# A change to a kernel

A Trainium2 kernel in raw Bass. Each change is traced through the code before it is run; then its result is given, and at the end why.

## The inputs

From the reference program:

~~~python
D_MODEL = 1024
BATCH = 1
SEQ = 512
DEPTH = 4
N_MIXERS = 3
N_ATTN_LAYERS = (DEPTH + 2) // 3
N_CONV_LAYERS = (DEPTH + 1) // 3
N_POOL_LAYERS = DEPTH // 3
N_HEADS = 8
HEAD_DIM = D_MODEL // N_HEADS // 2
ROT_DIM = HEAD_DIM // 4
ROPE_THETA = 500000.0
Q_BLOCK = 128
LAMBDA_STD = 0.1
CONV_WIDTH = 31
POOL_WINDOWS = (2, 4, 8, 16)
N_POOL_GROUPS = len(POOL_WINDOWS)
POOL_GROUP = D_MODEL // N_POOL_GROUPS
D_FF = int(math.ceil(8 * D_MODEL / 3 / 256) * 256)
ALPHA = float((2 * DEPTH) ** 0.25)
BETA = float((8 * DEPTH) ** -0.25)
LN_EPS = 1e-5
kernel_name = 'hybrid_diffattn_conformer_pool_deepnorm'
_drawn_inputs = setup_inputs
def setup_inputs(seed: int = 0) -> dict:
    key = jax.random.key(seed)
    ks = jax.random.split(key, 24)
    D = D_MODEL
    f32 = jnp.float32
    nrm = lambda k, shape, s: jax.random.normal(k, shape, f32) * s
    return {
        'x': nrm(ks[0], (BATCH, SEQ, D), 1.0),
        'attn_wqkv': nrm(ks[1], (N_ATTN_LAYERS, D, 3 * D), D ** -0.5),
        'attn_wo': nrm(ks[2], (N_ATTN_LAYERS, D, D), BETA * D ** -0.5),
        'attn_lambda': nrm(ks[3], (N_ATTN_LAYERS, 4, HEAD_DIM), LAMBDA_STD),
        'attn_subln_g': 1.0 + nrm(ks[4], (N_ATTN_LAYERS, 2 * HEAD_DIM), 0.02),
        'conv_pw1_w': nrm(ks[5], (N_CONV_LAYERS, D, 2 * D), D ** -0.5),
        'conv_pw1_b': nrm(ks[6], (N_CONV_LAYERS, 2 * D), 0.02),
        'conv_dw_w': nrm(ks[7], (N_CONV_LAYERS, CONV_WIDTH, D), CONV_WIDTH ** -0.5),
        'conv_dw_b': nrm(ks[8], (N_CONV_LAYERS, D), 0.02),
        'conv_ln_g': 1.0 + nrm(ks[9], (N_CONV_LAYERS, D), 0.02),
        'conv_ln_b': nrm(ks[10], (N_CONV_LAYERS, D), 0.02),
        'conv_pw2_w': nrm(ks[11], (N_CONV_LAYERS, D, D), BETA * D ** -0.5),
        'conv_pw2_b': nrm(ks[12], (N_CONV_LAYERS, D), 0.02),
        'pool_w': nrm(ks[13], (N_POOL_LAYERS, N_POOL_GROUPS, POOL_GROUP, POOL_GROUP), BETA * POOL_GROUP ** -0.5),
        'pool_b': nrm(ks[14], (N_POOL_LAYERS, D), 0.02),
        'pool_scale': 1.0 + nrm(ks[15], (N_POOL_LAYERS, D), 0.1),
        'ffn_w13': nrm(ks[16], (DEPTH, D, 2 * D_FF), D ** -0.5),
        'ffn_w2': nrm(ks[17], (DEPTH, D_FF, D), BETA * D_FF ** -0.5),
        'ln1_g': 1.0 + nrm(ks[18], (DEPTH, D), 0.02),
        'ln1_b': nrm(ks[19], (DEPTH, D), 0.02),
        'ln2_g': 1.0 + nrm(ks[20], (DEPTH, D), 0.02),
        'ln2_b': nrm(ks[21], (DEPTH, D), 0.02),
    }
def setup_inputs(seed=0):
    import zlib
    import numpy as np
    out = dict(_drawn_inputs(seed))
    spreads = {}
    factors = {'attn_lambda': 5.94,
     'attn_subln_g': 22.256,
     'conv_pw1_b': 8.0,
     'conv_dw_b': 8.0,
     'conv_ln_g': 24.937,
     'conv_ln_b': 23.495,
     'conv_pw2_b': 4.548,
     'pool_b': 4.57,
     'pool_scale': 3.584}
    for name, (base, spread) in spreads.items():
        noise = np.random.default_rng([zlib.crc32(name.encode()), seed]).standard_normal(out[name].shape)
        drawn = base * np.exp(spread * noise) if base else spread * noise
        out[name] = __import__('jax').numpy.asarray(drawn.astype(out[name].dtype))
    for name, factor in factors.items():
        out[name] = (out[name] * factor).astype(out[name].dtype)
    return out
~~~

## The kernel

This version passes the check below. Parts that the changes do not touch are left out, as marked.

~~~python
import math
from contextlib import ExitStack
import numpy as np
import concourse.bass as bass
from concourse import mybir
D, SEQ, DEPTH = 1024, 512, 4
P = 128
KD = D // P
TB = SEQ // P
BANK = 512
HEADS, HD = 8, 64
ROT = HD // 4
CONV_W = 31
PAD = CONV_W - 1
WINDOWS = (2, 4, 8, 16)
DFF = int(math.ceil(8 * D / 3 / 256) * 256)
FC = DFF // P
ALPHA = float((2 * DEPTH) ** 0.25)
EPS = 1e-5
RING = 4
LEAD = 2
TAIL = 4
ORDER = (2, 3, 0, 1)
UNIT = 8 * P
IN_ORDER = (0, 1, 2, 3)
PE_TAPS = (8, 8, 9, 9, 9, 9, 9, 9)
DIAGS = 16
MIXER = ("attention", "convolution", "pooling")
UNITS = {"attention": (("v", KD), ("qk", 2 * HEADS), ("wo", KD)),
         "convolution": (("pw1", 2 * KD), ("pw2", KD)),
         "pooling": ()}
def lambda_init(i):
    return 0.8 - 0.6 * math.exp(-0.3 * i)
def tap_starts(stream):
    starts = [0]
    for c in range(stream, KD, 2):
        starts.append(starts[-1] + CONV_W - PE_TAPS[c])
    return starts
def order_of(n):
    around_pooling = n // 2 < DEPTH and (MIXER[n // 2 % 3] == "pooling" and n % 2 == 0
                                         or n % 2 == 1 and n // 2 + 1 < DEPTH and MIXER[(n // 2 + 1) % 3] == "pooling")
    return IN_ORDER if around_pooling else ORDER
def to_pooling(b):
    return b % 2 == 0 and 0 < b < 2 * DEPTH and MIXER[b // 2 % 3] == "pooling"
def turned_before(b):
    return sum(TB for k in range(b) if not to_pooling(k))
def first_units():
    at, n = {}, 0
    for i in range(DEPTH):
        for stage, count in UNITS[MIXER[i % 3]] + (("up", 2 * FC), ("down", FC)):
            at[i, stage] = n
            n += count
    return at, n
AHEAD = 2
AHEAD_STAGES = ("v", "pw1", "up")
def ahead_starts():
    at, _ = first_units()
    return sorted(n for (i, stage), n in at.items() if stage in AHEAD_STAGES)
def ahead_place(u):
    for n, start in enumerate(ahead_starts()):
        if start <= u < start + AHEAD:
            return n, u - start
    return None
def ring_number(u):
    return u - AHEAD * sum(start <= u for start in ahead_starts())
def slot_user_before(u):
    place = ahead_place(u)
    if place:
        return ahead_starts()[place[0] - 1] + place[1] if place[0] else None
    for before in range(u - RING, -1, -1):
        if not ahead_place(before) and ring_number(before) == ring_number(u) - RING:
            return before
    return None
def up_bank(i, stage):
    return 4 if order_of(2 * i + (stage == "up") - 1) == ORDER else 0
def first_half(b):
    return slice(2 * P, SEQ) if order_of(b - 1) == ORDER else slice(0, 2 * P)
def second_half(b):
    return slice(0, 2 * P) if order_of(b - 1) == ORDER else slice(2 * P, SEQ)
def column_layout():
    at, n = {}, 0
    for j in range((DEPTH + 2) // 3):
        at["subln_g", j] = n
        n += 1
    for j in range((DEPTH + 1) // 3):
        for name, count in (("pw1_b", 2 * KD), ("dw_b", KD), ("dw_w", CONV_W * KD)):
            at[name, j] = n
            n += count
    return at, n
C_IDENT, C_MASK, C_COS, C_SIN = 0, P, 2 * P, 2 * P + SEQ
C_ALL = C_SIN + SEQ
GROUPS = len(WINDOWS)
EDGE = max(WINDOWS)
B_FIRST, B_EDGE = GROUPS * P, 2 * GROUPS * P
B_ALL = B_EDGE + GROUPS * EDGE
def build(nc, x, wqkv, wo, lam, pw1, cln_g, cln_b, pw2, pw2_b, pool_w, pool_b, pool_s, w13, w2, g1, b1, g2, b2,
          columns, constants, bands, out):
    f32, f32r, bf16 = mybir.dt.float32, mybir.dt.float32r, mybir.dt.bfloat16
    ALU, ACT, AX = mybir.AluOpType, mybir.ActivationFunctionType, mybir.AxisListType
# ... lines 100 to 102 left out
    def sb(name, shape, dt=f32):
        return ctx.enter_context(nc.sbuf_tensor(name, shape, dt))
    def sem(name):
        return ctx.enter_context(nc.semaphore(name))
# ... lines 107 to 114 left out
    xT_lo = sb("xT_lo", [P, KD, SEQ], f32r)
    hid = sb("hid", [P, FC * SEQ])
    raw = sb("raw", [P, RING, UNIT])
    w_hi = sb("w_hi", [P, RING, UNIT], f32r)
# ... lines 119 to 125 left out
    cst = sb("cst", [P, C_ALL])
    ident = cst[:, C_IDENT:C_IDENT + P]
    ident_b = sb("ident_b", [P, P], bf16)
    mask_b = sb("mask_b", [P, P], bf16)
# ... lines 130 to 135 left out
    var_eps = sb("var_eps", [P, 2])
    rstd = sb("rstd", [P, 2])
    row_sum = sb("row_sum", [P, 2])
    neg_mean = sb("neg_mean", [P, 2])
    sq_sum = sb("sq_sum", [P, 2])
    neg_half = sb("neg_half", [P, TB])
    neg_max = sb("neg_max", [P, 2, 2])
    den = sb("den", [P, 2, 2])
    rden = sb("rden", [P, 2, 2])
    eps_den = sb("eps_den", [P, 2, TB])
    o_sq = sb("o_sq", [P, TB])
    coef = sb("coef", [P, 2])
    o_nat = sb("o_nat", [P, TB, P])
    o_ms = sb("o_ms", [P, TB])
    o_rstd = sb("o_rstd", [P, TB])
    v_nat = hid[:, 0:TB * D].rearrange("p (t n) -> p t n", t=TB)
    oT0 = TB * D
    qk0 = oT0 + KD * SEQ
    qkT = hid[:, qk0:qk0 + 4 * SEQ].rearrange("p (r s n) -> p r s n", r=2, s=2)
    glu = hid[:, 0:KD * (PAD + SEQ)]
    dw0 = KD * (PAD + SEQ)
    diag = prob.rearrange("p a b n -> p (a b n)").rearrange("p (s n) -> p s n", n=P)
    z_nat = hid[:, 0:TB * D].rearrange("p (t n) -> p t n", t=TB)
    cln_g_rows, cln_b_rows = mix_gb[:, 0, :], hid[:, dw0 + KD * SEQ:dw0 + KD * SEQ + D]
    warm = sb("warm", [P, 1])
    pT = hid[:, 0:KD * SEQ].rearrange("p (k n) -> p k n", n=SEQ)
    pool_wt = prob.rearrange("p a b n -> p a (b n)")
    band = diff.rearrange("p a n -> p (a n)")
    band_edge = diffT[:, 0, 0:GROUPS * EDGE]
    ps = ctx.enter_context(nc.psum_tensor("ps", [P, 8, BANK], f32))
    T_BANK, S_BANK = 3, 4
    def o_bank(j):
        return 0 if j == HEADS - 1 else 2
    raw_loaded = [sem(f"raw_loaded{r}") for r in range(RING)]
    x_loaded, col_loaded, cst_loaded, lam_loaded = sem("x_loaded"), sem("col_loaded"), sem("cst_loaded"), sem("lam_loaded")
    ln_loaded, mix_loaded, stored = sem("ln_loaded"), sem("mix_loaded"), sem("stored")
    w_hi_done, w_lo_done, w_used = sem("w_hi_done"), sem("w_lo_done"), sem("w_used")
    a_hi_done, a_lo_done = sem("a_hi_done"), sem("a_lo_done")
    gate_done, gated = sem("gate_done"), sem("gated")
    y_ready, var_ready, rstd_ready, x_new = sem("y_ready"), sem("var_ready"), sem("rstd_ready"), sem("x_new")
    xT_ready, xT_hi_done, xT_lo_done = sem("xT_ready"), sem("xT_hi_done"), sem("xT_lo_done")
# ... lines 177 to 191 left out
    rope_lanes = [(n + half_rot) % ROT if n < ROT else n for n in range(32)]
    diag_done, diag_used = sem("diag_done"), sem("diag_used")
    chain_step = [sem("chain_step0"), sem("chain_step1")]
    conv_ready, cvar_done, crstd_done, ccentred, cnormed, swished, cback, chi_done, clo_done = (
        sem("conv_ready"), sem("cvar_done"), sem("crstd_done"), sem("ccentred"), sem("cnormed"), sem("swished"),
        sem("cback"), sem("chi_done"), sem("clo_done"))
    dve_step = sem("dve_step")
    def gated_before(i, stage):
        n = 0
        for j in range(i):
            n += FC + (KD if MIXER[j % 3] == "convolution" else 0)
        return n + (KD if stage == "up" and MIXER[i % 3] == "convolution" else 0)
    def chunks_before(i, stage):
        n = 0
        for j in range(i + 1):
            if j == i and stage != "down":
                return n
            if MIXER[j % 3] == "attention":
                n += KD
            if j < i:
                n += FC
        return n
    def weight_hi(u):
        place = ahead_place(u)
        return f_hi[:, place[1], :] if place else w_hi[:, ring_number(u) % RING, :]
    def weight_lo(u):
        place = ahead_place(u)
        return f_lo[:, place[1], :] if place else w_lo[:, ring_number(u) % RING, :]
    def loaded(u):
        return 16 * (u // RING + 1)
    def next_unit(i, half):
        if half == 0:
            return unit0[i, "up"]
        first = UNITS[MIXER[(i + 1) % 3]]
        return unit0[i + 1, first[0][0] if first else "up"]
    block = ctx.enter_context(nc.Block())
    @block.sync
    def _(sp):
        def load(u, src, i=None):
            r = u % RING
            step = 0 if i is None else i * RING
            if u >= RING:
                sp.wait_ge(w_hi_done, step + (u - RING + 1))
                sp.wait_ge(w_lo_done, step + (u - RING + 1))
            sp.dma_start(raw[:, r, :] if len(src.shape) == 2 else raw[:, r, :].rearrange("p (k n) -> p k n", n=src.shape[2]),
                         src).then_inc(raw_loaded[r], 16)
        def by_rows(w, c):
            return w[bass.ds(c * P, P), 0:D] if not isinstance(c, int) else w[c * P:(c + 1) * P, 0:D]
        def by_columns(w, c):
            v = w.rearrange("(k p) n -> p k n", p=P)
            return v[:, :, bass.ds(c, P)]
        def load_rows(w, u0, n):
            k = n % RING
            for c in range(k):
                load(u0 + c, by_rows(w, c))
            if n >= RING:
                with sp.Fori(0, n // RING) as i:
                    for c in range(RING):
                        load(u0 + k + c, by_rows(w, i * RING + (k + c)), i)
        def load_pairs(w, u0, n, first, second):
            for c in range(2):
                load(u0 + 2 * c, by_columns(w, first + c * P))
                load(u0 + 2 * c + 1, by_columns(w, second + c * P))
            with sp.Fori(0, n // 2 - 1) as i:
                for c in range(2):
                    for s, start in enumerate((first, second)):
                        load(u0 + RING + 2 * c + s, by_columns(w, i * (2 * P) + (start + (2 + c) * P)), i)
        for t in ORDER:
            sp.dma_start(x_nat[:, t, :], x[t * P:(t + 1) * P, :]).then_inc(x_loaded, 16)
        sp.dma_start(cst[:, :], constants).then_inc(cst_loaded, 16)
# ... lines 262 to 279 left out
    def _(pool):
# ... lines 281 to 287 left out
        for i in range(DEPTH):
            mixer = MIXER[i % 3]
            for half, (g, b) in enumerate(((g1, b1), (g2, b2))):
# ... lines 291 to 324 left out
                if half == 0 and mixer == "convolution":
                    pool.wait_ge(mix_loaded, 16)
                    pool.dma_start(cln_g_rows, cln_g[i // 3:i // 3 + 1, :].to_broadcast([P, D])).then_inc(mix_loaded, 16)
                    pool.dma_start(cln_b_rows, cln_b[i // 3:i // 3 + 1, :].to_broadcast([P, D])).then_inc(mix_loaded, 16)
                    pool.wait_ge(xT_ready, TB * (n + 1))
                    for t in ORDER:
# ... lines 331 to 343 left out
    def _(act):
        def split_w(u, i=None, scale=RING):
            r = u % RING
            step = 0 if i is None else i * scale
            turns = 0 if i is None else i * (16 * (scale // RING))
            act.wait_ge(raw_loaded[r], turns + loaded(u))
            if slot_user_before(u) is not None:
                act.wait_ge(w_used, step + (slot_user_before(u) + 1))
            nc.scalar.activation(weight_hi(u), raw[:, r, :], ACT.Copy).then_inc(w_hi_done, 1)
        def split_a(src, slot):
            nc.scalar.activation(a_hi[:, slot, :], src, ACT.Copy).then_inc(a_hi_done, 1)
        def transposed(b, s):
            t = order_of(b - 1)[s]
            act.wait_ge(xT_ready, TB * b + s + 1)
            src = ps[:, 2 * t:2 * t + 2, :].rearrange("p b (k n) -> p (b k) n", n=P)
            if to_pooling(b):
                nc.scalar.activation(pT[:, :, t * P:(t + 1) * P], src, ACT.Copy).then_inc(pT_done, 1)
            else:
                nc.scalar.activation(xT_hi[:, :, t * P:(t + 1) * P], src, ACT.Copy).then_inc(xT_hi_done, 1)
# ... lines 363 to 366 left out
            def pair(c, it=None):
                for k in range(1 if c == 0 else 0, 2):
                    split_w(u0 + 2 * c + LEAD + k, it)
                step = 0 if it is None else it * RING
                act.wait_ge(w_used, step + (u0 + 2 * c + which + 1))
                if g0 + c >= 2:
                    act.wait_ge(gated, (0 if it is None else it * 2) + (g0 + c - 1))
                kind = dict(bias=bias(c)) if bias else {}
                nc.scalar.activation(gate[:, c % 2, :], ps[:, bank + 2 * (c % 2) + which, :], func, **kind).then_inc(gate_done, 1)
# ... lines 376 to 388 left out
            def chunk(c, it=None):
                arrived(c, it)
                if c >= RING:
                    act.wait_ge(w_used, (0 if it is None else it * RING) + (u0 + c - RING + 1))
                src = hid[:, base + c * SEQ:base + (c + 1) * SEQ] if it is None else \
                    hid[:, bass.ds(it * (RING * SEQ) + (base + c * SEQ), SEQ)]
                split_a(src, c % RING)
# ... lines 396 to 412 left out
            def squares(s):
                t = order_of(b - 1)[s]
                act.wait_ge(mean_ready, TB * (b - 1) + s + 1)
                nc.scalar.activation(ps[:, 2 * t:2 * t + 2, :], x_nat[:, t, :].rearrange("p (b n) -> p b n", b=2), ACT.Square,
                                     bias=neg_mean[:, s % 2:s % 2 + 1], accum_out=sq_sum[:, s % 2:s % 2 + 1]).then_inc(sq_done, 1)
# ... lines 418 to 435 left out
        act.wait_ge(cst_loaded, 16)
        nc.scalar.activation(ident_b[:, :], ident, ACT.Copy).then_inc(setup_act, 1)
        nc.scalar.activation(mask_b[:, :], cst[:, C_MASK:C_MASK + P], ACT.Copy).then_inc(setup_act, 1)
        for s in range(TB):
# ... lines 440 to 445 left out
        for i in range(DEPTH):
            mixer = MIXER[i % 3]
            if mixer == "attention":
# ... lines 449 to 458 left out
                def at(it, n, base):
                    return base if it is None else it * (2 * n) + base
                def exps(j, c, it):
                    k = TB * (H0 + j) + c
                    act.wait_ge(max_done, at(it, TB, k + 1))
                    w = (c + 1) * P
                    for m in range(2):
                        e = nc.scalar.activation(prob[:, c % 2, m, 0:w], ps[:, S_BANK + 2 * (c % 2) + m, 0:w], ACT.Exp,
                                                 bias=neg_max[:, c % 2, m:m + 1], accum_out=den[:, c % 2, m:m + 1])
                    e.then_inc(exp_done, 1)
                def turned(j, c, it):
                    act.wait_ge(diff_turned, at(it, TB, TB * (H0 + j) + c + 1))
                    w = (c + 1) * P
                    nc.scalar.activation(diffT[:, c % 2, 0:w], ps[:, T_BANK, 0:w], ACT.Copy).then_inc(diffT_done, 1)
                def square(j, it):
                    act.wait_ge(pv_done, at(it, TB, TB * (H0 + j + 1)))
                    for c in range(TB):
                        e = nc.scalar.activation(gate[:, 0, c * P:(c + 1) * P], ps[:, o_bank(j), c * P:(c + 1) * P], ACT.Square,
                                                 accum_out=o_sq[:, c:c + 1])
                    e.then_inc(o_squared, 1)
                def out_head(j, it):
                    act.wait_ge(o_turned, at(it, 1, H0 + j + 1))
                    lo = oT0 + j * SEQ
                    dst = hid[:, lo:lo + SEQ] if it is None else hid[:, bass.ds(it * (2 * SEQ) + lo, SEQ)]
                    nc.scalar.activation(dst, ps[:, o_bank(j), :], ACT.Copy, scale=gain[:, i // 3:i // 3 + 1]).then_inc(oT_done, 1)
                def step(j, it=None):
# ... lines 485 to 510 left out
                def chunk(c):
                    act.wait_ge(oT_done, H0 + c + 1)
                    if c >= RING:
                        act.wait_ge(w_used, w0 + c - RING + 1)
                    split_a(hid[:, oT0 + c * SEQ:oT0 + (c + 1) * SEQ], c % RING)
                square(y - 1, None)
                exps(y, 0, None)
# ... lines 518 to 549 left out
            elif mixer == "convolution":
                c0 = col["pw1_b", i // 3] + KD
                tap_at = [col["dw_w", i // 3] + c * CONV_W + k for c in range(KD) for k in range(PE_TAPS[c])]
                def diagonal(n):
                    if n >= DIAGS:
                        act.wait_ge(diag_used, n - DIAGS + 1)
                    nc.scalar.activation(diag[:, n % DIAGS, :], ident, ACT.Copy,
                                         scale=cols[:, tap_at[n]:tap_at[n] + 1]).then_inc(diag_done, 1)
                up(i, "pw1", KD, ACT.Sigmoid, lambda c: cols[:, c0 + c:c0 + c + 1])
                nc.scalar.activation(warm[:, :], neg_half[:, 0:1], ACT.Silu).then_inc(setup_act, 1)
                w0 = unit0[i, "pw2"]
                act.wait_ge(col_loaded, 16)
                for n in range(sum(PE_TAPS)):
                    if n == DIAGS:
                        for c in range(LEAD, RING):
                            split_w(w0 + c)
                    diagonal(n)
                for s, t in enumerate(ORDER):
                    act.wait_ge(cnormed, s + 1)
                    nc.scalar.activation(z_nat[:, t, :], z_nat[:, t, :], ACT.Silu).then_inc(swished, 1)
                    act.wait_ge(cback, s + 1)
                    src = ps[:, 2 * t:2 * t + 2, :].rearrange("p b (k n) -> p (b k) n", n=P)
                    nc.scalar.activation(xT_hi[:, :, t * P:(t + 1) * P], src, ACT.Copy).then_inc(chi_done, 1)
                for c in range(RING, KD):
                    split_w(w0 + c)
                blocks(i, 0)
            else:
                blocks(i, 0)
            up(i, "up", FC, ACT.Silu, None)
            g0 = gated_before(i, "up")
            def arrived(c, it):
                act.wait_ge(gated, (0 if it is None else it * RING) + (g0 + c + 1))
            down(i, "down", FC, 0, arrived)
            blocks(i, 1)
    @block.vector
    def _(dve):
        steps = [0]
        def link(ins, it=None, per=0):
            steps[0] += 1
            ins.then_inc(dve_step, 1)
            dve.wait_ge(dve_step, steps[0] if it is None else it * per + steps[0])
        def split_w(u, it=None):
            r = u % RING
            dve.wait_ge(w_hi_done, (0 if it is None else it * RING) + (u + 1))
            nc.vector.tensor_tensor(weight_lo(u), raw[:, r, :], weight_hi(u).bitcast(f32), ALU.subtract).then_inc(w_lo_done, 1)
        def split_a(src, slot, n):
            dve.wait_ge(a_hi_done, n)
            nc.vector.tensor_tensor(a_lo[:, slot, :], src, a_hi[:, slot, :].bitcast(f32), ALU.subtract).then_inc(a_lo_done, 1)
        def down(i, stage, n, base):
            u0, a0 = unit0[i, stage], chunks_before(i, stage)
            def chunk(c, it=None):
                src = hid[:, base + c * SEQ:base + (c + 1) * SEQ] if it is None else \
                    hid[:, bass.ds(it * (RING * SEQ) + (base + c * SEQ), SEQ)]
                split_a(src, c % RING, (0 if it is None else it * RING) + (a0 + c + 1))
            chunk(0)
# ... lines 605 to 618 left out
        def normalise(i, half, s, last_unit, onward):
# ... lines 620 to 643 left out
            nc.vector.tensor_scalar(var_eps[:, part], sq_sum[:, part], 1.0 / D, EPS, ALU.mult, ALU.add).then_inc(var_ready, 1)
            if s and onward:
                transposed(n + 1, s - 1)
            dve.wait_ge(ln_centred, TB * n + s + 1)
            dve.wait_ge(rstd_ready, TB * n + s + 1)
            nc.vector.scalar_tensor_tensor(xs, centred, rstd[:, part], ln_gb[:, 1, :], ALU.mult, ALU.add).then_inc(x_new, 1)
        def transposed(b, s):
            t = order_of(b - 1)[s]
            dve.wait_ge(xT_hi_done, turned_before(b) + s + 1)
            src = ps[:, 2 * t:2 * t + 2, :].rearrange("p b (k n) -> p (b k) n", n=P)
            at = slice(t * P, (t + 1) * P)
            nc.vector.tensor_tensor(xT_lo[:, :, at], src, xT_hi[:, :, at].bitcast(f32), ALU.subtract).then_inc(xT_lo_done, 1)
        def blocks(i, half, last_unit):
            b = 2 * i + half + 1
            onward = b < 2 * DEPTH and not to_pooling(b)
            from_pooling = b % 2 and MIXER[i % 3] == "pooling"
            def split_ahead():
                for k in range(AHEAD):
                    split_w(next_unit(i, half) + k)
            if onward and not from_pooling:
                split_ahead()
            for s in range(TB):
                if s == TB - 1 and from_pooling:
                    split_ahead()
                normalise(i, half, s, last_unit, onward)
# ... lines 669 to 689 left out
        for i in range(DEPTH):
            mixer = MIXER[i % 3]
            if mixer == "attention":
# ... lines 693 to 695 left out
                PER = 2 * (4 * 2 + 2)
                def at(it, n, base):
                    return base if it is None else it * (2 * n) + base
                def head_max(j, c, it):
                    k = TB * (H0 + j) + c
                    dve.wait_ge(s_ready, at(it, TB, k + 1))
                    src = ps[:, S_BANK + 2 * (c % 2):S_BANK + 2 * (c % 2) + 2, 0:(c + 1) * P]
                    nc.vector.tensor_reduce(neg_max[:, c % 2, :], src, AX.X, ALU.max, negate=True).then_inc(max_done, 1)
                def combine(j, c, it):
                    dve.wait_ge(exp_done, at(it, TB, TB * (H0 + j) + c + 1))
                    par, w = c % 2, (c + 1) * P
                    nc.vector.scalar_tensor_tensor(eps_den[:, j % 2, c:c + 1], den[:, par, 0:1], 2 * HD * EPS, den[:, par, 0:1],
                                                   ALU.mult, ALU.mult)
                    link(nc.vector.reciprocal(rden[:, par, 1:2], den[:, par, 1:2]), it, PER)
                    link(nc.vector.scalar_tensor_tensor(coef[:, par:par + 1], den[:, par, 0:1], rden[:, par, 1:2],
                                                        neg_lam[:, j3:j3 + 1], ALU.mult, ALU.mult), it, PER)
                    nc.vector.scalar_tensor_tensor(diff[:, par, 0:w], prob[:, par, 1, 0:w], coef[:, par:par + 1],
                                                   prob[:, par, 0, 0:w], ALU.mult, ALU.add).then_inc(diff_done, 1)
                def mean_square(j, it):
                    dve.wait_ge(o_squared, at(it, 1, H0 + j + 1))
                    nc.vector.tensor_tensor(o_ms[:, :], o_sq[:, :], eps_den[:, j % 2, :], ALU.add).then_inc(o_ms_done, 1)
                def norm_head(j, it):
                    dve.wait_ge(o_rstd_done, at(it, 1, H0 + j + 1))
                    nc.vector.tensor_tensor(o_nat[:, :, :], ps[:, o_bank(j), :].rearrange("p (t n) -> p t n", t=TB),
                                            o_rstd[:, :].unsqueeze(2).to_broadcast([P, TB, P]), ALU.mult).then_inc(o_normed, 1)
                def rope_first(r, it=None):
                    s, scale = r % 2, HD ** -0.5 if r % 2 == 0 else 1.0
                    dve.wait_ge(w_used, (0 if it is None else it * RING) + (u0 + r + 1))
                    nc.vector.scalar_tensor_tensor(mix_scratch[:, s, :], ps[:, s, :], scale, cst[:, C_COS:C_COS + SEQ],
                                                   ALU.mult, ALU.mult)
                    nc.vector.stream_shuffle(rope_scratch[:, s, :], ps[:, s, :], rope_lanes).then_inc(rope_taken, 1)
                def rope_second(r, it=None):
                    s, par, scale = r % 2, r // 2 % 2, HD ** -0.5 if r % 2 == 0 else 1.0
                    dve.wait_ge(rope_taken, at(it, 2, 2 * H0 + r + 1))
                    link(nc.vector.scalar_tensor_tensor(qkT[:, par, s, :], rope_scratch[:, s, :], scale, cst[:, C_SIN:C_SIN + SEQ],
                                                        ALU.mult, ALU.mult), it, PER)
                    nc.vector.tensor_tensor(qkT[:, par, s, :], qkT[:, par, s, :], mix_scratch[:, s, :], ALU.add).then_inc(roped, 1)
# ... lines 733 to 771 left out
                def chunk(c):
                    split_a(hid[:, oT0 + c * SEQ:oT0 + (c + 1) * SEQ], c % RING, a0 + c + 1)
                head_max(y, 0, None)
                head_max(y, 1, None)
# ... lines 776 to 809 left out
            elif mixer == "convolution":
                u0, g0 = unit0[i, "pw1"], gated_before(i, "pw1")
                padded = glu.rearrange("p (k n) -> p k n", n=PAD + SEQ)
                link(nc.vector.memset(padded[:, :, 0:PAD], 0.0))
                starts = [tap_starts(0), tap_starts(1)]
                dws = [hid[:, dw0 + c * SEQ:dw0 + (c + 1) * SEQ] for c in range(KD)]
                def tap(stream, m):
                    d = max(j for j in range(KD // 2) if starts[stream][j] <= m)
                    c, n = 2 * d + stream, m - starts[stream][d]
                    k = CONV_W - 1 - n
                    at = c * (PAD + SEQ) + k
                    src, w = hid[:, at:at + SEQ], col["dw_w", 0] + c * CONV_W + k
                    if n == 0:
                        b = col["dw_b", 0] + c
                        nc.vector.tensor_scalar(dws[c], src, cols[:, w:w + 1], cols[:, b:b + 1],
                                                ALU.mult, ALU.add).then_inc(chain_step[stream], 1)
                    else:
                        dve.wait_ge(chain_step[stream], m)
                        nc.vector.scalar_tensor_tensor(dws[c], src, cols[:, w:w + 1], dws[c],
                                                       ALU.mult, ALU.add).then_inc(chain_step[stream], 1)
                def glued(c):
                    dve.wait_ge(gate_done, g0 + c + 1)
                    dve.wait_ge(w_used, u0 + 2 * c + 1)
                    b = col["pw1_b", 0] + c
                    at = c * (PAD + SEQ) + PAD
                    nc.vector.scalar_tensor_tensor(hid[:, at:at + SEQ], ps[:, up_bank(i, "pw1") + 2 * (c % 2), :], cols[:, b:b + 1], gate[:, c % 2, :],
                                                   ALU.add, ALU.mult).then_inc(gated, 1)
                ALONE, PACE = 8, 6
                totals = [starts[0][-1], starts[1][-1]]
                x_at, y_at = 0, 0
                for c in range(KD):
                    for k in range(1 if c == 0 else 0, 2):
                        split_w(u0 + 2 * c + LEAD + k)
                    if c == 1:
                        dve.wait_ge(gated, g0 + 1)
                        for m in range(ALONE):
                            tap(0, m)
                        x_at = ALONE
                    if c >= 2:
                        dve.wait_ge(gated, g0 + c)
                        for m in range(PACE):
                            tap(1, y_at + m)
                            tap(0, x_at + m)
                        x_at, y_at = x_at + PACE, y_at + PACE
                    glued(c)
                dve.wait_ge(gated, g0 + KD)
                while y_at < totals[1]:
                    tap(1, y_at)
                    y_at += 1
                    if x_at < totals[0]:
                        tap(0, x_at)
                        x_at += 1
                def centred(s, t):
                    dve.wait_ge(conv_ready, s + 1)
                    for h in range(2):
                        st = nc.vector.bn_stats(stats[:, s % 2, h, :], ps[:, 2 * t + h, :])
                    link(st)
                    link(nc.vector.bn_aggr(mean_var[:, s % 2, :], stats[:, s % 2, :, :].rearrange("p h n -> p (h n)")))
                    nc.vector.tensor_scalar(var_eps[:, s % 2:s % 2 + 1], mean_var[:, s % 2, 1:2], EPS, None, ALU.add).then_inc(cvar_done, 1)
                    if s == 0:
                        dve.wait_ge(mix_loaded, 48)
                    nc.vector.scalar_tensor_tensor(z_nat[:, t, :], ps[:, 2 * t:2 * t + 2, :].rearrange("p b n -> p (b n)"),
                                                   mean_var[:, s % 2, 0:1], cln_g_rows, ALU.subtract, ALU.mult).then_inc(ccentred, 1)
                def scaled(s, t):
                    dve.wait_ge(crstd_done, s + 1)
                    dve.wait_ge(ccentred, s + 1)
                    nc.vector.scalar_tensor_tensor(z_nat[:, t, :], z_nat[:, t, :], rstd[:, s % 2:s % 2 + 1], cln_b_rows,
                                                   ALU.mult, ALU.add).then_inc(cnormed, 1)
                def back_lo(s, t):
                    dve.wait_ge(chi_done, s + 1)
                    src = ps[:, 2 * t:2 * t + 2, :].rearrange("p b (k n) -> p (b k) n", n=P)
                    at = slice(t * P, (t + 1) * P)
                    nc.vector.tensor_tensor(xT_lo[:, :, at], src, xT_hi[:, :, at].bitcast(f32), ALU.subtract).then_inc(clo_done, 1)
                w0 = unit0[i, "pw2"]
                for c in range(LEAD, RING):
                    split_w(w0 + c)
                for s, t in enumerate(ORDER):
                    centred(s, t)
                    if s:
                        back_lo(s - 1, ORDER[s - 1])
                    scaled(s, t)
                back_lo(TB - 1, ORDER[TB - 1])
                for c in range(RING, KD):
                    split_w(w0 + c)
                blocks(i, 0, unit0[i, "pw2"] + KD - 1)
# ... lines 895 to 898 left out
            def pair(c, it=None):
                for k in range(1 if c == 0 else 0, 2):
                    split_w(u0 + 2 * c + LEAD + k, it)
                dve.wait_ge(gate_done, (0 if it is None else it * 2) + (g0 + c + 1))
                dve.wait_ge(w_used, (0 if it is None else it * RING) + (u0 + 2 * c + 2))
                dst = hid[:, c * SEQ:(c + 1) * SEQ] if it is None else hid[:, bass.ds(it * (2 * SEQ) + c * SEQ, SEQ)]
                nc.vector.tensor_tensor(dst, gate[:, c % 2, :], ps[:, bank + 2 * (c % 2) + 1, :], ALU.mult).then_inc(gated, 1)
            pair(0)
# ... lines 907 to 911 left out
            blocks(i, 1, unit0[i, "down"] + FC - 1)
    @block.tensor
    def _(pe):
        def exact(dst, lhs, rhs, start, stop, check=False):
            nc.tensor.matmul(dst, lhs[0], rhs[0], start=start, stop=False, skip_group_check=check)
            nc.tensor.matmul(dst, lhs[0], rhs[1], start=False, stop=False, skip_group_check=check)
            return nc.tensor.matmul(dst, lhs[1], rhs[0], start=False, stop=stop, skip_group_check=check)
        def split_ready(u, it=None):
            step = 0 if it is None else it * RING
            pe.wait_ge(w_hi_done, step + (u + 1))
            pe.wait_ge(w_lo_done, step + (u + 1))
        def up_unit(u, bank, it=None, part=None):
            if part != 1:
                split_ready(u, it)
            ks = range(KD) if part is None else range(part * KD // 2, (part + 1) * KD // 2)
            for k in ks:
                w = [x[:, k * P:(k + 1) * P] for x in (weight_hi(u), weight_lo(u))]
                m = exact(ps[:, bank, :], w, (xT_hi[:, k, :], xT_lo[:, k, :]), k == 0, k == KD - 1)
            if part != 0:
                m.then_inc(w_used, 1)
        def up_columns(u, bank, at):
            split_ready(u)
            for k in range(KD):
                w = [x[:, k * P:(k + 1) * P] for x in (weight_hi(u), weight_lo(u))]
                m = exact(ps[:, bank, at], w, (xT_hi[:, k, at], xT_lo[:, k, at]), k == 0, k == KD - 1)
            return m
# ... lines 938 to 940 left out
            def pair(c, it=None):
                if g0 + c >= 2:
                    pe.wait_ge(gated, (0 if it is None else it * 2) + (g0 + c - 1))
                for s in range(2):
                    up_unit(u0 + 2 * c + s, bank + 2 * (c % 2) + s, it)
# ... lines 946 to 956 left out
        def down_block(acts, u, t, start, stop, half=None):
            lhs = [a[:, t * P:(t + 1) * P] for a in acts]
            for h in range(2):
                m = exact(ps[:, 2 * t + h, :], lhs, [w[:, h * BANK:(h + 1) * BANK] for w in (weight_hi(u), weight_lo(u))], start, stop)
            return m
        def chunk_ready(n, it=None):
            step = 0 if it is None else it * RING
            pe.wait_ge(a_hi_done, step + n)
            pe.wait_ge(a_lo_done, step + n)
        def turn(b, s):
            t = order_of(b - 1)[s]
            if b:
                pe.wait_ge(x_new, TB * (b - 1) + s + 1)
            for k in range(KD):
                m = nc.tensor.transpose(ps[:, 2 * t + k // 4, (k % 4) * P:(k % 4 + 1) * P], x_nat[:, t, k * P:(k + 1) * P], ident)
            m.then_inc(xT_ready, 1)
        def pool_turn(b, t):
# ... lines 974 to 987 left out
        def turned(b):
            pe.wait_ge(xT_hi_done, turned_before(b + 1))
            pe.wait_ge(xT_lo_done, turned_before(b + 1))
        def v_block(u0, c, t):
            return down_block((xT_hi[:, c, :], xT_lo[:, c, :]), u0 + c, t, c == 0, c == KD - 1)
        def ahead(b, k):
            if k == 0:
                pe.wait_ge(xT_hi_done, turned_before(b) + 2)
                pe.wait_ge(xT_lo_done, turned_before(b) + 2)
            i, stage = b // 2, "up" if b % 2 else UNITS[MIXER[b // 2 % 3]][0][0]
            u0 = unit0[i, stage]
            if stage == "v":
                split_ready(u0 + k)
                for t in order_of(b - 1)[:2]:
                    v_block(u0, k, t)
            else:
                up_columns(u0 + k, up_bank(i, stage) + k, first_half(b))
        def turns_end(b):
            ahead(b, 0)
            turn(b, 2)
            ahead(b, 1)
            turn(b, 3)
            ahead(b, 2)
# ... lines 1011 to 1013 left out
            def acts(c):
                return a_hi[:, c % RING, :], a_lo[:, c % RING, :]
            def chunk(c, it=None):
                chunk_ready(a0 + c + 1, it)
                split_ready(u0 + c, it)
                for s, t in enumerate(first_banks):
                    if c == 0 and s == 2:
                        bank_free()
                    m = down_block(acts(c), u0 + c, t, c == 0, False)
                m.then_inc(w_used, 1)
# ... lines 1024 to 1036 left out
            def acts(c):
                return a_hi[:, c % RING, :], a_lo[:, c % RING, :]
# ... lines 1039 to 1064 left out
        for i in range(DEPTH):
            mixer = MIXER[i % 3]
            if mixer == "attention":
# ... lines 1068 to 1082 left out
                def at(it, n, base):
                    return base if it is None else it * (2 * n) + base
                def unit(r, it=None, part=None):
                    if r >= 2 and part != 1:
                        pe.wait_ge(rope_taken, at(it, 2, 2 * H0 + r - 1))
                    up_unit(u0 + r, r % 2, it, part)
# ... lines 1089 to 1105 left out
                def turn_diff(j, c, it):
                    k = TB * (H0 + j) + c
                    pe.wait_ge(diff_done, at(it, TB, k + 1))
                    if k:
                        pe.wait_ge(diffT_done, at(it, TB, k))
                    for kc in range(c + 1):
                        e = nc.tensor.transpose(ps[:, T_BANK, kc * P:(kc + 1) * P], diff[:, c % 2, kc * P:(kc + 1) * P], ident)
                    e.then_inc(diff_turned, 1)
                def values(j, c, it):
                    k = TB * (H0 + j) + c
                    if c == 0 and H0 + j and j < HEADS - 1:
                        pe.wait_ge(oT_done, at(it, 1, H0 + j))
                    pe.wait_ge(diffT_done, at(it, TB, k + 1))
                    for kc in range(c + 1):
                        lo = kc * D + j * P
                        v = hid[:, lo:lo + P] if it is None else hid[:, bass.ds(it * (2 * P) + lo, P)]
                        e = nc.tensor.matmul(ps[:, o_bank(j), c * P:(c + 1) * P], diffT[:, c % 2, kc * P:(kc + 1) * P], v,
                                             start=kc == 0, stop=kc == c)
                    e.then_inc(pv_done, 1)
                def turn_head(j, it):
                    pe.wait_ge(o_normed, at(it, 1, H0 + j + 1))
                    for c in range(TB):
                        e = nc.tensor.transpose(ps[:, o_bank(j), c * P:(c + 1) * P], o_nat[:, c, :], ident)
                    e.then_inc(o_turned, 1)
# ... lines 1130 to 1162 left out
                z = y + 1
                def part(c, t, last=False):
                    chunk_ready(a0 + c + 1)
                    split_ready(w0 + c)
                    m = down_block((a_hi[:, c, :], a_lo[:, c, :]), w0 + c, t, c == 0, False)
                    if last:
                        m.then_inc(w_used, 1)
                scores(y, 0, None)
# ... lines 1171 to 1212 left out
                pe.wait_ge(oT_done, H0 + HEADS)
                part(0, 0, True)
                part(1, 0, True)
                part(2, 0, True)
                part(3, 0)
                part(3, 1)
                part(3, 3, True)
                heads += HEADS
                down_end(i, "wo", KD)
            elif mixer == "convolution":
                u0, g0 = unit0[i, "pw1"], gated_before(i, "pw1")
                up(i, "pw1", KD)
                pe.wait_ge(gated, g0 + KD)
                def conv_out(c, t):
                    return ps[:, 2 * t + c // 4, (c % 4) * P:(c % 4 + 1) * P]
                def chain(c, t):
                    at = dw0 + c * SEQ + t * P
                    return nc.tensor.matmul(conv_out(c, t), hid[:, at:at + P], ident, start=False, stop=c % 4 == 3)
                def chain_ready(c):
                    pe.wait_ge(chain_step[c % 2], tap_starts(c % 2)[c // 2 + 1])
                n = 0
                for c in range(KD):
                    for k in range(PE_TAPS[c]):
                        n += 1
                        pe.wait_ge(diag_done, n)
                        for t in range(TB):
                            at = c * (PAD + SEQ) + k + t * P
                            m = nc.tensor.matmul(conv_out(c, t), hid[:, at:at + P], diag[:, (n - 1) % DIAGS, :],
                                                 start=c % 4 == 0 and k == 0, stop=False)
                        m.then_inc(diag_used, 1)
                for c in range(KD - 2):
                    chain_ready(c)
                    for t in range(TB):
                        chain(c, t)
                for c in range(KD - 2, KD):
                    chain_ready(c)
                for t in ORDER:
                    for c in range(KD - 2, KD):
                        m = chain(c, t)
                    m.then_inc(conv_ready, 1)
                w0, b = unit0[i, "pw2"], 2 * i + 1
                def back(s):
                    t = ORDER[s]
                    pe.wait_ge(swished, s + 1)
                    for c in range(KD):
                        m = nc.tensor.transpose(conv_out(c, t), z_nat[:, t, c * P:(c + 1) * P], ident)
                    m.then_inc(cback, 1)
                def first_units_of(s):
                    t = ORDER[s]
                    pe.wait_ge(chi_done, s + 1)
                    pe.wait_ge(clo_done, s + 1)
                    for c in range(RING):
                        if s == 0:
                            split_ready(w0 + c)
                        m = down_block((xT_hi[:, c, :], xT_lo[:, c, :]), w0 + c, t, c == 0, False)
                        if s == TB - 1:
                            m.then_inc(w_used, 1)
                def later_units(s):
                    t = ORDER[s]
                    for c in range(RING, KD):
                        if s == 0:
                            split_ready(w0 + c)
                        m = down_block((xT_hi[:, c, :], xT_lo[:, c, :]), w0 + c, t, False, c == KD - 1)
                        if s == TB - 1:
                            m.then_inc(w_used, 1)
                    if s < TB - 1:
                        m.then_inc(y_ready, 1)
# ... lines 1280 to 1289 left out
            else:
                b = 2 * i + 1
                def pooled_out(t):
                    pe.wait_ge(pT_done, t + 1)
                    for g in range(GROUPS):
                        half = (g % 2) * 2 * P
                        for part in range(2):
                            m = nc.tensor.matmul(ps[:, 2 * t + g // 2, half:half + 2 * P], pT[:, 2 * g + part, t * P:(t + 1) * P],
                                                 pool_wt[:, part, g * 2 * P:(g + 1) * 2 * P],
                                                 start=g % 2 == 0 and part == 0, stop=g % 2 == 1 and part == 1)
                    m.then_inc(y_ready if t < TB - 1 else pw_done, 1)
                pe.wait_ge(pool_scaled, 2)
# ... lines 1302 to 1327 left out
def pooling_bands():
    c = np.zeros((P, B_ALL), np.float32)
    frm, to = np.arange(P)[:, None], np.arange(P)[None, :]
    for g, w in enumerate(WINDOWS):
        near = (frm <= to) & (frm > to - w)
        c[:, g * P:(g + 1) * P] = near / np.float32(w) - np.eye(P)
        c[:, B_FIRST + g * P:B_FIRST + (g + 1) * P] = near / np.minimum(to + 1, w).astype(np.float32) - np.eye(P)
        c[:, B_EDGE + g * EDGE:B_EDGE + (g + 1) * EDGE] = (frm - P > to[:, :EDGE] - w) / np.float32(w)
    return c
def kernel(**inputs):
# ... lines 1338 to 1340 left out
    at, n = column_layout()
    columns = np.zeros((P, n), np.float32)
    def put(name, j, v):
        v = v.reshape(-1, P).T
        columns[:, at[name, j]:at[name, j] + v.shape[1]] = v
    for j in range(a["attn_subln_g"].shape[0]):
        put("subln_g", j, a["attn_subln_g"][j])
    for j in range(a["conv_pw1_b"].shape[0]):
        put("pw1_b", j, a["conv_pw1_b"][j])
        put("dw_b", j, a["conv_dw_b"][j])
        taps = a["conv_dw_w"][j].reshape(CONV_W, KD, P).transpose(2, 1, 0)
        columns[:, at["dw_w", j]:at["dw_w", j] + CONV_W * KD] = taps.reshape(P, KD * CONV_W)
    send = {
        "x": a["x"][0], "wqkv": a["attn_wqkv"], "wo": a["attn_wo"], "lam": a["attn_lambda"].reshape(-1, 4 * HD),
# ... lines 1355 to 1362 left out
    for name, v in send.items():
        arrays[f"in_{name}"] = np.ascontiguousarray(v)
        aps[name] = nc.dram_tensor(f"in_{name}", v.shape, mybir.dt.from_np(v.dtype), kind="ExternalInput").ap()
    out = nc.dram_tensor("out", (SEQ, D), mybir.dt.float32, kind="ExternalOutput").ap()
# ... lines 1367 to 1370 left out
~~~

## The check

Each version is built for the chip and then run in the instruction-level simulator with its race detector on. The run must end, and the outputs must be finite and agree with the reference within bounds. A version can fail by a data race, a semaphore race, a deadlock, NaN or inf, wrong values, a read of memory that it has not written, or a refusal by the build. The simulator fills memory that was never written with NaN and refuses most reads of bytes that still belong to an earlier tile.

## Change 1, to the kernel above

~~~diff
--- before.py
+++ after.py
@@ -23,7 +23,7 @@
 ORDER = (2, 3, 0, 1)
 UNIT = 8 * P
 IN_ORDER = (0, 1, 2, 3)
-PE_TAPS = (8, 8, 9, 9, 9, 9, 9, 9)
+PE_TAPS = (10, 10, 10, 10, 10, 10, 11, 11)
 DIAGS = 16
 MIXER = ("attention", "convolution", "pooling")
 UNITS = {"attention": (("v", KD), ("qk", 2 * HEADS), ("wo", KD)),
@@ -155,7 +155,10 @@
     glu = hid[:, 0:KD * (PAD + SEQ)]
     dw0 = KD * (PAD + SEQ)
     diag = prob.rearrange("p a b n -> p (a b n)").rearrange("p (s n) -> p s n", n=P)
-    z_nat = hid[:, 0:TB * D].rearrange("p (t n) -> p t n", t=TB)
+    z_at = {t: s * D for s, t in enumerate(ORDER[:TB - 1])}
+    z_at[ORDER[TB - 1]] = dw0 + KD * SEQ + D
+    def z_nat(t):
+        return hid[:, z_at[t]:z_at[t] + D]
     cln_g_rows, cln_b_rows = mix_gb[:, 0, :], hid[:, dw0 + KD * SEQ:dw0 + KD * SEQ + D]
     warm = sb("warm", [P, 1])
     pT = hid[:, 0:KD * SEQ].rearrange("p (k n) -> p k n", n=SEQ)
@@ -566,7 +569,7 @@
                     diagonal(n)
                 for s, t in enumerate(ORDER):
                     act.wait_ge(cnormed, s + 1)
-                    nc.scalar.activation(z_nat[:, t, :], z_nat[:, t, :], ACT.Silu).then_inc(swished, 1)
+                    nc.scalar.activation(z_nat(t), z_nat(t), ACT.Silu).then_inc(swished, 1)
                     act.wait_ge(cback, s + 1)
                     src = ps[:, 2 * t:2 * t + 2, :].rearrange("p b (k n) -> p (b k) n", n=P)
                     nc.scalar.activation(xT_hi[:, :, t * P:(t + 1) * P], src, ACT.Copy).then_inc(chi_done, 1)
@@ -845,13 +848,16 @@
                         for m in range(ALONE):
                             tap(0, m)
                         x_at = ALONE
+                    if c == KD - 1:
+                        glued(c)
                     if c >= 2:
                         dve.wait_ge(gated, g0 + c)
                         for m in range(PACE):
                             tap(1, y_at + m)
                             tap(0, x_at + m)
                         x_at, y_at = x_at + PACE, y_at + PACE
-                    glued(c)
+                    if c < KD - 1:
+                        glued(c)
                 dve.wait_ge(gated, g0 + KD)
                 while y_at < totals[1]:
                     tap(1, y_at)
@@ -868,12 +874,12 @@
                     nc.vector.tensor_scalar(var_eps[:, s % 2:s % 2 + 1], mean_var[:, s % 2, 1:2], EPS, None, ALU.add).then_inc(cvar_done, 1)
                     if s == 0:
                         dve.wait_ge(mix_loaded, 48)
-                    nc.vector.scalar_tensor_tensor(z_nat[:, t, :], ps[:, 2 * t:2 * t + 2, :].rearrange("p b n -> p (b n)"),
+                    nc.vector.scalar_tensor_tensor(z_nat(t), ps[:, 2 * t:2 * t + 2, :].rearrange("p b n -> p (b n)"),
                                                    mean_var[:, s % 2, 0:1], cln_g_rows, ALU.subtract, ALU.mult).then_inc(ccentred, 1)
                 def scaled(s, t):
                     dve.wait_ge(crstd_done, s + 1)
                     dve.wait_ge(ccentred, s + 1)
-                    nc.vector.scalar_tensor_tensor(z_nat[:, t, :], z_nat[:, t, :], rstd[:, s % 2:s % 2 + 1], cln_b_rows,
+                    nc.vector.scalar_tensor_tensor(z_nat(t), z_nat(t), rstd[:, s % 2:s % 2 + 1], cln_b_rows,
                                                    ALU.mult, ALU.add).then_inc(cnormed, 1)
                 def back_lo(s, t):
                     dve.wait_ge(chi_done, s + 1)
@@ -1230,32 +1236,48 @@
                     return nc.tensor.matmul(conv_out(c, t), hid[:, at:at + P], ident, start=False, stop=c % 4 == 3)
                 def chain_ready(c):
                     pe.wait_ge(chain_step[c % 2], tap_starts(c % 2)[c // 2 + 1])
-                n = 0
-                for c in range(KD):
-                    for k in range(PE_TAPS[c]):
-                        n += 1
-                        pe.wait_ge(diag_done, n)
-                        for t in range(TB):
-                            at = c * (PAD + SEQ) + k + t * P
-                            m = nc.tensor.matmul(conv_out(c, t), hid[:, at:at + P], diag[:, (n - 1) % DIAGS, :],
-                                                 start=c % 4 == 0 and k == 0, stop=False)
-                        m.then_inc(diag_used, 1)
+                taps = [(c, k) for c in range(KD) for k in range(PE_TAPS[c])]
+                early = len(taps) - DIAGS
+                def tap(n, t):
+                    c, k = taps[n]
+                    at = c * (PAD + SEQ) + k + t * P
+                    return nc.tensor.matmul(conv_out(c, t), hid[:, at:at + P], diag[:, n % DIAGS, :],
+                                            start=c % 4 == 0 and k == 0, stop=False)
+                def last_taps(t, last=False):
+                    for n in range(early, len(taps)):
+                        if t == ORDER[0]:
+                            pe.wait_ge(diag_done, n + 1)
+                        m = tap(n, t)
+                        if last:
+                            m.then_inc(diag_used, 1)
+                def last_chains(t):
+                    for c in range(KD - 2, KD):
+                        chain_ready(c)
+                        m = chain(c, t)
+                    m.then_inc(conv_ready, 1)
+                for n in range(early):
+                    pe.wait_ge(diag_done, n + 1)
+                    for t in range(TB):
+                        m = tap(n, t)
+                    m.then_inc(diag_used, 1)
                 for c in range(KD - 2):
                     chain_ready(c)
                     for t in range(TB):
                         chain(c, t)
-                for c in range(KD - 2, KD):
-                    chain_ready(c)
-                for t in ORDER:
-                    for c in range(KD - 2, KD):
-                        m = chain(c, t)
-                    m.then_inc(conv_ready, 1)
+                last_taps(ORDER[0])
+                last_taps(ORDER[1])
+                last_chains(ORDER[0])
+                last_taps(ORDER[2])
+                last_chains(ORDER[1])
+                last_taps(ORDER[3], True)
+                last_chains(ORDER[2])
+                last_chains(ORDER[3])
                 w0, b = unit0[i, "pw2"], 2 * i + 1
                 def back(s):
                     t = ORDER[s]
                     pe.wait_ge(swished, s + 1)
                     for c in range(KD):
-                        m = nc.tensor.transpose(conv_out(c, t), z_nat[:, t, c * P:(c + 1) * P], ident)
+                        m = nc.tensor.transpose(conv_out(c, t), z_nat(t)[:, c * P:(c + 1) * P], ident)
                     m.then_inc(cback, 1)
                 def first_units_of(s):
                     t = ORDER[s]
~~~

### Trace

1. The hunks in order.
 - `PE_TAPS` becomes six 10s and two 11s. It feeds `tap_starts`, `tap_at`, `diag_done`, `diag_used` and `chain_step`.
 - `z_nat` becomes a function of t over `hid`, with base `z_at[t]`.
 - The ACT Silu uses `z_nat(t)`.
 - DVE issues `glued(7)` before the paced taps of trip c=7. It touches `gated`, `gate` and the up banks.
 - `centred` and `scaled` use `z_nat(t)`.
 - PE issues the last 16 taps block by block and mixes them with the chains of channels 6 and 7. It touches PSUM banks 0–7, `diag_used` and `conv_ready`. `back` reads `z_nat(t)`.

2. Do both engines still cover all 31 taps? PE does k=0..9 for c=0..5 and k=0..10 for c=6,7. DVE uses `k = CONV_W - 1 - n`. For c=0, n runs 0..20, so k runs 30..10; for c=6, n runs 0..19, so k runs 30..11. Nothing is doubled or missed. `tap_starts(0)` is 0,21,42,63,83 and `tap_starts(1)` is the same. `tap_at` is built from the same tuple with 60+22=82 entries, so ACT scales diagonal n with the weight of PE's `taps[n]`. The count agrees.

3. Do the DVE taps read a channel before it is gated?
 - c=1 does stream-0 m 0..7 on channel 0 after `gated` g0+1.
 - c=2 does m 0..5 on channel 1 and 8..13 on channel 0 after g0+2.
 - c=4 does y 12..17 and x 20..25. From m=21 that is channel 2, under g0+4.
 - c=5 does y 18..23. From m=21 that is channel 3, again covered, by g0+5.
 - c=7 does y 30..35 (channel 3) and x 38..43. From m=42 that is channel 4, under g0+7.

 The tail then has y 36..82 (47 taps) and x 44..82 (39 taps), so x finishes inside the y loop. Each n>0 tap waits `chain_step[stream]` at m, which covers its accumulator's last write. An n==0 tap starts a different `dws[c]`. All reads are covered.

4. Can the early `glued(7)` hang? It waits `gate_done` g0+8 and `w_used` u0+15.
 - PE's pair 7 needs `gated` g0+6, supplied by `glued(5)`, and the splits of u0+14 and u0+15, which DVE issued in trip c=6.
 - ACT's pair 7 first splits u0+16 and u0+17. DVE's own splits of these precede `glued(7)` and wait only on that ACT work. ACT's gate then wants `gated` g0+6.
 - Nothing in this ring waits for a DVE tap of trip 7. `glued(6)` was issued at the end of trip 6, so the following wait for g0+7 is also met.
 - `glued(7)` reads bank+2 after `w_used` u0+15. PE's next unit writes bank+3, another bank. The Trainium skill's PSUM page makes collisions a matter of bank × quadrant, so the two stay apart.

 No cycle exists.

5. Do the z ranges fit and stay clear of live data? `glu` is 8*542 = 4336 columns, so `dw0`=4336. dw ends at 8432 and `cln_b_rows` occupies 8432..9455. `z_at` gives t=2 at 0, t=3 at 1024, t=0 at 2048 and t=1 at 4336+4096+1024 = 9456, ending at 10480. DFF is 2816 and FC is 22, so `hid` has 11264 columns. All four slices are in range, disjoint from each other, and clear of the dw rows and the bias rows.

6. Can z overwrite a `glu` column that a late PE tap still reads? `early` is 82-16 = 66. Taps 60..70 belong to c=6, so the late set is c=6 with k=6..10 and all of c=7. The lowest late column is 6*542+6 = 3258. `conv_ready` reaches 1, 2 and 3 while late work may remain, but the z ranges released by those values end at 3071. The fourth z lies past 9456. Late chains read from 4336+6*512 = 7408 up to 8431, which also misses every z. Early reads of columns below 3072 are earlier matmuls on PE, and the TensorE page states that matmuls start and complete in program order, so `conv_ready` covers them. DVE's own taps on those columns are covered by `chain_ready` for both streams at 83 before the first `conv_ready`. This closes the main suspicion.

7. Is 9456..10479 free before and after? Layer 0's FFN used chunks 18–20 there. Its down matmuls waited for both activation splits and precede the convolution on PE, and `conv_ready` passes that order to DVE. The slice is fully written by `centred` before `scaled` and Silu read it, so nothing unwritten is read. Later FFN `up` writes chunk 18 only after `w_used` from PE units issued behind `back`, and after a gate from ACT issued behind the Silu.

8. Do the diagonals deadlock or get overwritten? ACT's `diagonal(n)` waits `diag_used` at n-15. The largest, n=81, wants 66. The early loop gives exactly 66 increments, one per tap, so the last 16 diagonals need none of the delayed increments. Slots for n=66..81 are 16 different slots, so none is reused while the four t passes read them. The first late pass waits `diag_done` n+1 up to 82, and the later passes follow it on the same queue. The pass for `ORDER[3]` adds 16, a final total of 82. Each reuse, such as n=66 over n=50 needing 51, waits for the last t of the earlier tap.

9. Is PSUM accumulation intact? Bank 2t holds c=0..3: start at c=0,k=0, every tap early, stop at `chain(3,t)`. Bank 2t+1 starts at c=4,k=0, also early (tap 40). Channels 5, 6 and 7 use disjoint columns without start. By the PSUM page, cleared written-bits make their first write overwrite and later ones add. Chains 4 and 5 do not stop the group. Late taps of 6 and 7 precede `chain(6,t)` and `chain(7,t)` for each t, and the last carries the stop. c=7's first-ever write, in the late pass, still finds its columns clear. Sums are complete when `conv_ready` fires.

10. Do DVE reads collide with the remaining PE writes? `conv_ready`=1 is raised after `last_chains(2)`. DVE then reads banks 4,5 while PE writes banks 6,7, 0,1 and 2,3. At 2 it reads banks 6,7, while the remaining PE work is banks 0–3. At 3, banks 0,1 against 2,3. `back(s)` writes a block's banks only after `swished`, which follows `cnormed` and `ccentred`. The order `ORDER` in PE's increments matches DVE's (s,t).

11. Does the new wait order lock? PE's late work needs `diag_done` from ACT and `chain_step` from DVE, both issued before those engines wait for PE's `conv_ready` or `cback`. DVE's `back_lo(0)` waits for `back(0)`, after all late chains on PE, which need no later DVE step. The first-unit and back schedule at lines 1280–1289 is left out and the diff does not alter it.

12. Operand forms: `z_nat(t)` is a two-dimensional [128,1024] fp32 slice of SBUF. The Silu, the scalar_tensor_tensor with a flattened two-bank PSUM source, and the [128,128] transpose inputs keep their former shapes. No buffer is added.

13. Weighing: no fault follows from any step. The riskiest access is the write of `z_nat(2)` while three blocks of late taps are outstanding. It is closed by `early = len(taps) - DIAGS` with the new `z_at`, which keep those reads at column 3258 or above. The forecast is a pass.

Verdict before the run: it passes the check (chance of passing: 90 in 100).

### Result

The version passed the check.

## Why change 1 passed

A near version failed with a data race:

~~~text
RaceCondition: Single-core race (core 0)
WRITE(hid) without proper synchronization with prior op READ(hid) which is PE instruction #3637, but this WRITE is only synchronized with PE instructions through #3636.
Prior Instruction I-8446 :  PE Matmult out=[dt.float32@ps_set+1792:[[4096, 128], [1, 128]]] in=[dt.float32@prob_set+256:[[2048, 128], [1, 128]], dt.float32@hid_set+3386:[[11264, 128], [1, 128]]] start_tensor_calc=False stop_tensor_calc=False tile_size=(128, 128) tile_position=(0, 0)  update:S[diag_used]++1
[cut]
~~~

From that version to this one:

~~~diff
--- before.py
+++ after.py
@@ -156,5 +156,8 @@
     dw0 = KD * (PAD + SEQ)
     diag = prob.rearrange("p a b n -> p (a b n)").rearrange("p (s n) -> p s n", n=P)
-    z_nat = hid[:, 0:TB * D].rearrange("p (t n) -> p t n", t=TB)
+    z_at = {t: s * D for s, t in enumerate(ORDER[:TB - 1])}
+    z_at[ORDER[TB - 1]] = dw0 + KD * SEQ + D
+    def z_nat(t):
+        return hid[:, z_at[t]:z_at[t] + D]
     cln_g_rows, cln_b_rows = mix_gb[:, 0, :], hid[:, dw0 + KD * SEQ:dw0 + KD * SEQ + D]
     warm = sb("warm", [P, 1])
@@ -567,5 +570,5 @@
                 for s, t in enumerate(ORDER):
                     act.wait_ge(cnormed, s + 1)
-                    nc.scalar.activation(z_nat[:, t, :], z_nat[:, t, :], ACT.Silu).then_inc(swished, 1)
+                    nc.scalar.activation(z_nat(t), z_nat(t), ACT.Silu).then_inc(swished, 1)
                     act.wait_ge(cback, s + 1)
                     src = ps[:, 2 * t:2 * t + 2, :].rearrange("p b (k n) -> p (b k) n", n=P)
@@ -872,10 +875,10 @@
                     if s == 0:
                         dve.wait_ge(mix_loaded, 48)
-                    nc.vector.scalar_tensor_tensor(z_nat[:, t, :], ps[:, 2 * t:2 * t + 2, :].rearrange("p b n -> p (b n)"),
+                    nc.vector.scalar_tensor_tensor(z_nat(t), ps[:, 2 * t:2 * t + 2, :].rearrange("p b n -> p (b n)"),
                                                    mean_var[:, s % 2, 0:1], cln_g_rows, ALU.subtract, ALU.mult).then_inc(ccentred, 1)
                 def scaled(s, t):
                     dve.wait_ge(crstd_done, s + 1)
                     dve.wait_ge(ccentred, s + 1)
-                    nc.vector.scalar_tensor_tensor(z_nat[:, t, :], z_nat[:, t, :], rstd[:, s % 2:s % 2 + 1], cln_b_rows,
+                    nc.vector.scalar_tensor_tensor(z_nat(t), z_nat(t), rstd[:, s % 2:s % 2 + 1], cln_b_rows,
                                                    ALU.mult, ALU.add).then_inc(cnormed, 1)
                 def back_lo(s, t):
@@ -1275,5 +1278,5 @@
                     pe.wait_ge(swished, s + 1)
                     for c in range(KD):
-                        m = nc.tensor.transpose(conv_out(c, t), z_nat[:, t, c * P:(c + 1) * P], ident)
+                        m = nc.tensor.transpose(conv_out(c, t), z_nat(t)[:, c * P:(c + 1) * P], ident)
                     m.then_inc(cback, 1)
                 def first_units_of(s):
~~~

The riskiest point is writing the normalised rows into `hid` while PE still reads `glu` for later blocks. `conv_ready` now rises while taps of later blocks are still to be issued, and it orders a write only behind matmuls issued before its increment. The late reads start at 6*542+6 = 3258. With `z_at`, the first three blocks take 0..3071 and the last takes 9456..10479, so no late read is hit.

The near version kept `z_nat = hid[:, 0:TB * D]`, which puts t=3 at 3072..4095. The message's PE read at hid+3386 is 6*542+6+128: channel 6, k=6, t=1. prob+256 is diagonal slot 2 (n=66), and ps+1792 is bank 3, column 256. It is the first matmul of `last_taps(ORDER[3], True)`, issued just after `last_chains(ORDER[1])` raises `conv_ready` to 2. That fits "synchronized with PE instructions through #3636". The writer is not named; likely it is `centred`'s `scalar_tensor_tensor` for t=3, which waits only for 2.

The original kernel kept the same layout safe by issuing every tap for every t before its first `conv_ready` increment. The rule, from the message and the code, is that a write must be ordered behind each prior read of its bytes. Only the simulator ran; the chip was not run.

The trace in hindsight. The forecast was right, and step 6 decided it: late reads begin at column 3258, above the 3071 where the first three z ranges end, and the fourth lies past 9456. Step 13 is false in "three blocks of late taps are outstanding": when `conv_ready` first rises, `last_taps(ORDER[1])` has already been issued, so taps of two blocks remain, t=0 and t=1. It also names `z_nat(2)` as the riskiest write; old t=2 was 2048..3071, already clear, while old t=3 at 3072..4095 is the one that overlaps. Step 10 lists more banks than PE still writes: channels 6 and 7 go only to bank 2t+1, so the remaining writes are to banks 7, 1 and 3 at `conv_ready` 1, banks 1 and 3 at 2, and bank 3 at 3; its conclusion that DVE reads other banks stands. The other recounted numbers hold. Step 4 rests partly on left-out lines around `pair`, and step 11 on the left-out back schedule; the pass settles both for the simulator only.

To carry over. When a completion signal is moved ahead of work that still reads a shared buffer, list the columns that the remaining reads touch for each signal value, and check that every write released by that value misses them.
